# A change to a kernel

A Trainium2 kernel in Tile. Each change is traced through the code before it is run; then its result is given, and at the end why.

## The inputs

From the reference program:

~~~python
D_MODEL = 2048
BATCH = 1
SEQ = 256
DEPTH = 1
D_MIX = D_MODEL
A_HEADS = 4
A_HEAD_DIM = 128
A_VDIM = 2 * A_HEAD_DIM
A_WIDTH = A_HEADS * A_VDIM
Q_BLOCK = 128
M_HEADS = 4
M_QK_DIM = 128
M_VDIM = 256
M_WIDTH = M_HEADS * M_VDIM
M_CHUNK = 128
CONV_K = 4
GATE_CAP = 15.0
D_FF = 256 * ((8 * D_MODEL // 3 + 255) // 256)
EPS = 1e-6
SPLIT_SIZES = [
    A_HEADS * 2 * A_HEAD_DIM,
    A_HEADS * 2 * A_HEAD_DIM,
    A_WIDTH,
    M_HEADS * M_QK_DIM,
    M_HEADS * M_QK_DIM,
    M_WIDTH,
    M_WIDTH,
    M_HEADS,
    M_HEADS,
]
N_IN = sum(SPLIT_SIZES)
kernel_name = 'hymba_style_diffattn_mlstm_macaron'
_drawn_inputs = setup_inputs
def setup_inputs(seed: int = 0) -> dict:
    key = jax.random.key(seed)
    ks = jax.random.split(key, 24)
    f32 = jnp.float32
    def nrm(k, shape, scale):
        return jax.random.normal(k, shape, f32) * scale
    def gain(k, shape):
        return 1.0 + 0.02 * jax.random.normal(k, shape, f32)
    f_bias = jnp.linspace(3.0, 6.0, M_HEADS, dtype=f32)[None, :] + nrm(ks[13], (DEPTH, M_HEADS), 0.1)
    return {
        'x': nrm(ks[0], (BATCH, SEQ, D_MODEL), 1.0),
        'ffn1_norm': gain(ks[1], (DEPTH, D_MODEL)),
        'ffn1_w_gate': nrm(ks[2], (DEPTH, D_MODEL, D_FF), D_MODEL ** -0.5),
        'ffn1_w_up': nrm(ks[3], (DEPTH, D_MODEL, D_FF), D_MODEL ** -0.5),
        'ffn1_w_down': nrm(ks[4], (DEPTH, D_FF, D_MODEL), D_FF ** -0.5),
        'mix_norm': gain(ks[5], (DEPTH, D_MODEL)),
        'w_in': nrm(ks[6], (DEPTH, D_MODEL, N_IN), D_MODEL ** -0.5),
        'lam_q1': nrm(ks[7], (DEPTH, A_HEAD_DIM), 0.1),
        'lam_k1': nrm(ks[8], (DEPTH, A_HEAD_DIM), 0.1),
        'lam_q2': nrm(ks[9], (DEPTH, A_HEAD_DIM), 0.1),
        'lam_k2': nrm(ks[10], (DEPTH, A_HEAD_DIM), 0.1),
        'attn_head_norm': gain(ks[11], (DEPTH, A_HEADS, A_VDIM)),
        'conv_w': nrm(ks[12], (DEPTH, CONV_K, 1, 2 * M_HEADS * M_QK_DIM), CONV_K ** -0.5),
        'conv_b': nrm(ks[14], (DEPTH, 2 * M_HEADS * M_QK_DIM), 0.01),
        'b_igate': nrm(ks[15], (DEPTH, M_HEADS), 0.1),
        'b_fgate': f_bias,
        'mlstm_head_norm': gain(ks[16], (DEPTH, M_HEADS, M_VDIM)),
        'w_out': nrm(ks[17], (DEPTH, D_MIX, D_MODEL), D_MIX ** -0.5),
        'ffn2_norm': gain(ks[18], (DEPTH, D_MODEL)),
        'ffn2_w_gate': nrm(ks[19], (DEPTH, D_MODEL, D_FF), D_MODEL ** -0.5),
        'ffn2_w_up': nrm(ks[20], (DEPTH, D_MODEL, D_FF), D_MODEL ** -0.5),
        'ffn2_w_down': nrm(ks[21], (DEPTH, D_FF, D_MODEL), D_FF ** -0.5),
        'final_norm': gain(ks[22], (D_MODEL,)),
    }
def setup_inputs(seed=0):
    import zlib
    import numpy as np
    out = dict(_drawn_inputs(seed))
    spreads = {}
    factors = {'ffn1_norm': 5.133,
     'mix_norm': 2.869,
     'lam_k1': 3.802,
     'lam_q2': 3.709,
     'attn_head_norm': 142.518,
     'conv_b': 64.0,
     'b_igate': 200.0,
     'mlstm_head_norm': 188.994,
     'ffn2_norm': 28.343,
     'final_norm': 22.564}
    for name, (base, spread) in spreads.items():
        noise = np.random.default_rng([zlib.crc32(name.encode()), seed]).standard_normal(out[name].shape)
        drawn = base * np.exp(spread * noise) if base else spread * noise
        out[name] = __import__('jax').numpy.asarray(drawn.astype(out[name].dtype))
    for name, factor in factors.items():
        out[name] = (out[name] * factor).astype(out[name].dtype)
    return out
~~~

## The kernel

This version passes the check below. Parts that the changes do not touch are left out, as marked.

~~~python
import functools
import math
from contextlib import ExitStack
import concourse.bass as bass
import concourse.tile as tile
from concourse import mybir
from concourse._compat import with_exitstack
F32 = mybir.dt.float32
F32R = mybir.dt.float32r
BF16 = mybir.dt.bfloat16
AF = mybir.ActivationFunctionType
ALU = mybir.AluOpType
AX = mybir.AxisListType
PSUM = bass.MemoryType.PSUM
P = 128
D = 2048
S = 256
NT = S // P
KD = D // P
F = 5632
KF = F // P
CW = 512
NH = 4
DK = 128
VD = 256
EPS = 1e-6
CAP = 15.0
LAM_INIT = 0.8 - 0.6 * math.exp(0.0)
NEG = -1.0e30
UK = 2
NP = 4
PARTS = (4, 4, 3)
LK = 4
AHEAD = 400
XLATE = 75
WARM = 10
FLUSH = 3
G_FFN1, G_MIX, G_FFN2, G_CW, G_CB, G_ATT, G_ML = 0, 16, 32, 48, 80, 88, 96
N_PAR = 104
@with_exitstack
def tile_trunk_layer(ctx: ExitStack, tc: tile.TileContext, x, xt, par, bias_if, lamv, fnorm,
                     wg1, wu1, wd1, wqk0, wqk1, wqk2, win, wout, wg2, wu2, wd2, out):
    nc = tc.nc
    const = ctx.enter_context(tc.tile_pool(name="const", bufs=1))
    big = ctx.enter_context(tc.tile_pool(name="big", bufs=1))
    slots = ctx.enter_context(tc.tile_pool(name="slots", bufs=22))
    work = ctx.enter_context(tc.tile_pool(name="work", bufs=8))
    wr = ctx.enter_context(tc.tile_pool(name="wr", bufs=4))
    wrp = ctx.enter_context(tc.tile_pool(name="wrp", bufs=3))
    wsp = ctx.enter_context(tc.tile_pool(name="wsp", bufs=4))
    small = ctx.enter_context(tc.tile_pool(name="small", bufs=2))
    ps_acc = ctx.enter_context(tc.tile_pool(name="ps_acc", bufs=6, space=PSUM))
    ps_tr = ctx.enter_context(tc.tile_pool(name="ps_tr", bufs=2, space=PSUM))
    wqk = [wqk0, wqk1, wqk2]
    uid = [0]
    def nm(s):
        uid[0] += 1
        return f"{s}_{uid[0]}"
    prm = const.tile([P, N_PAR], F32, name="prm")
    nc.scalar.dma_start(prm, par)
    zeros = work.tile([P, CW], BF16, tag="w", name="zeros")
    nc.vector.memset(zeros, 0.0)
    touch = const.tile([1, 2], F32, name="touch")
    nc.vector.memset(touch, 0.0)
    nc.scalar.copy(touch[:, 0:1], touch[:, 1:2])
    warm = ps_tr.tile([P, CW], F32, tag="tr", name="warm")
    for _ in range(WARM):
        nc.tensor.matmul(warm, zeros[:, 0:P], zeros, start=True, stop=True)
    ident = const.tile([P, P], F32, name="ident")
    nc.gpsimd.memset(ident, 0.0)
    nc.gpsimd.affine_select(out=ident, in_=ident, compare_op=ALU.not_equal, fill=1.0, base=0,
                            pattern=[[-1, P]], channel_multiplier=1)
    ones = const.tile([P, P], F32, name="ones")
    nc.gpsimd.memset(ones, 1.0)
    upper = const.tile([P, P], F32, name="upper")
    nc.gpsimd.affine_select(out=upper, in_=ones, compare_op=ALU.is_ge, fill=0.0, base=0,
                            pattern=[[1, P]], channel_multiplier=-1)
    mhalf = const.tile([P, 8], F32, name="mhalf")
    nc.gpsimd.memset(mhalf, -0.5)
    ident_b = const.tile([P, P], BF16, name="ident_b")
    nc.vector.tensor_copy(ident_b, ident)
    mask_qk = const.tile([P, P], BF16, name="mask_qk")
# ... lines 83 to 85 left out
    mask_kq = const.tile([P, P], BF16, name="mask_kq")
# ... lines 87 to 89 left out
    nsel = const.tile([NH, NH, P], F32, name="nsel")
    nc.vector.tensor_scalar(nsel, ident[0:NH, 0:NH].unsqueeze(2).to_broadcast([NH, NH, P]),
                            -1.0, None, op0=ALU.mult)
    xres = big.tile([P, NT, D], F32, name="xres")
    def split_gain(src, gcol, hi, lo):
        nc.scalar.activation(hi, src, AF.Copy, scale=prm[:, gcol:gcol + 1])
        nc.vector.scalar_tensor_tensor(lo, src, prm[:, gcol:gcol + 1], hi.bitcast(F32),
                                       op0=ALU.mult, op1=ALU.subtract)
    def split(src, hi, lo):
        nc.scalar.copy(hi, src)
        nc.vector.tensor_tensor(out=lo, in0=src, in1=hi.bitcast(F32), op=ALU.subtract)
    def pair_tiles(pool, tag, shape):
        return (pool.tile(shape, F32R, tag=tag + "h", name=nm(tag + "h")),
                pool.tile(shape, F32R, tag=tag + "l", name=nm(tag + "l")))
    def load_w(src, pieces):
        raw = wr.tile([P, LK, src.shape[2]], F32, tag="raw", name=nm("raw"))
        with tc.high_priority(offset=AHEAD):
            o = 0
            for n in pieces:
                nc.sync.dma_start(raw[:, o:o + n, :], src[:, o:o + n, :])
                o += n
        return raw
    def split_w(raw, pieces):
        hi, lo = pair_tiles(wsp, "w", list(raw.shape))
        with tc.high_priority(offset=AHEAD):
            o = 0
            for n in pieces:
                split(raw[:, o:o + n, :], hi[:, o:o + n, :], lo[:, o:o + n, :])
                o += n
        return hi, lo
    def mm3(acc, lh, ll, rh, rl, first, last, on=False):
        nc.tensor.matmul(acc, lh, rh, start=first, stop=False, skip_group_check=on)
        nc.tensor.matmul(acc, lh, rl, start=False, stop=False, skip_group_check=on)
        nc.tensor.matmul(acc, ll, rh, start=False, stop=last, skip_group_check=on)
    def halves(xp, k, hb):
        if ("pair", k // 2) in xp:
            xh, xl = xp["pair", k // 2]
            i = 2 * (k % 2) + hb
            return xh[:, i, :], xl[:, i, :]
        xh, xl = xp[k // 4]
        sl = slice(hb * P, (hb + 1) * P)
        return xh[:, k % 4, sl], xl[:, k % 4, sl]
    pending = []
    def flush():
        for f in pending:
            f()
        pending.clear()
    def linear(xp, w, nk, last_units=1, ahead=None, in_pieces=False, w0=0):
        n = w.shape[3]
        accs = [ps_acc.tile([P, CW], F32, tag="acc", name=nm("acc"))[:, 0:n] for _ in range(NT)]
        def products(hb, u, rh, rl):
            for t in range(UK):
                k = u * UK + t
                mm3(accs[hb], *halves(xp, k, hb), rh[:, t, :], rl[:, t, :], k == 0, k == nk - 1)
        nu = nk // UK
        tail = []
        for u in range(nu):
            if u == FLUSH:
                flush()
            if ahead is not None and u % 2 == 0:
                ahead(u)
                ahead(u + 1)
            o = u * UK % LK
            if o == 0:
                raw = load_w(w[w0 + u * UK // LK],
                             (LK,) if not in_pieces else (UK, UK) if u else (1, 1, UK))
            rh, rl = split_w(raw[:, o:o + UK, :], (1, 1) if u == 0 and in_pieces else (UK,))
            products(0, u, rh, rl)
            if u < nu - last_units:
                products(1, u, rh, rl)
            else:
                tail.append((u, rh, rl))
        for t in tail:
            products(1, *t)
        return accs
    def rsq(ssum, n, div, name):
        v = small.tile([P, n], F32, tag="rsq_v", name=nm("rsqv"))
        nc.vector.tensor_scalar(v, ssum, 1.0 / div, EPS, op0=ALU.mult, op1=ALU.add)
        r = small.tile([P, n], F32, tag=name, name=nm(name))
        nc.gpsimd.tensor_tensor(out=r, in0=v, in1=mhalf[:, 0:n], op=ALU.pow)
        return r
    def square_sum(src, acc, scale=1.0):
        j = small.tile([P, CW], BF16, tag="junk", name=nm("junk"), bufs=1)
        nc.scalar.activation(j[:, 0:src.shape[-1]], src, AF.Square, scale=scale, accum_out=acc)
    def finish_norm(parts):
        tot = small.tile([P, NT], F32, tag="tot", name=nm("tot"))
        nc.vector.tensor_reduce(out=tot, in_=parts, axis=AX.X, op=ALU.add)
        return rsq(tot, NT, float(D), "rstd")
    def chunk_to_xt(c, gbase, xp, pairs=False):
        if not pairs:
            hi, lo = (slots.tile([P, 4, S], F32R, tag="s", name=nm("xt")) for _ in range(2))
            xp[c] = (hi, lo)
        for j in range(0, 4, 2):
            tr = ps_tr.tile([P, 2, S], F32, tag="tr", name=nm("tr"))
# ... lines 184 to 196 left out
    A1, B1, A2, B2, S1, S2, S3, S4 = range(8)
    def gained(src, gcol):
        g = slots.tile([P, 8, P], F32, tag="s", name=nm("xg"))
        for i in range(2):
            nc.scalar.activation(g[:, 2 * i:2 * i + 2, :].rearrange("p a b -> p (a b)"), src[:, i, :],
                                 AF.Copy, scale=prm[:, gcol + i:gcol + i + 1])
        return g
    def sum_tiles(xp, pair):
        xp["pair", pair] = tuple(slots.tile([P, 8, P], F32R, tag="s", name=nm("xs")) for _ in range(2))
        return xp["pair", pair]
    def sums(g):
        for o, a, b, op in ((S1, B1, B2, ALU.subtract), (S3, A1, B1, ALU.subtract),
                            (S2, S1, A1, ALU.subtract), (S4, A2, S2, ALU.add)):
            nc.vector.tensor_tensor(out=g[:, o, :], in0=g[:, a, :], in1=g[:, b, :], op=op)
    def residual(accs, c, scale, parts):
        for hb in range(NT):
            xs = xres[:, hb, c * CW:(c + 1) * CW]
            nc.vector.scalar_tensor_tensor(xs, accs[hb], scale, xs, op0=ALU.mult, op1=ALU.add)
            if parts is not None:
                square_sum(xs, parts[:, hb, c:c + 1])
    def hid_transposes(hs, hi, lo):
        for j in range(0, 4, 2):
            tr = ps_tr.tile([P, 2, S], F32, tag="tr", name=nm("tr"))
            for i in range(2):
                for hb in range(NT):
                    nc.tensor.transpose(tr[:, i, hb * P:(hb + 1) * P],
                                        hs[hb][:, (j + i) * P:(j + i + 1) * P], ident)
            split(tr, hi[:, j:j + 2, :], lo[:, j:j + 2, :])
    def wk(name):
        return work.tile([P, CW], F32, tag="w", name=nm(name))
    def gate(src, r):
        s = wk("sg")
        nc.scalar.activation(s, src, AF.Silu, scale=r)
        return s
    def gated(src, r, s):
        h = wk("hv")
        nc.vector.scalar_tensor_tensor(h, src, r, s, op0=ALU.mult, op1=ALU.mult)
        return h
    def soon(extra=40):
        return tc.high_priority(offset=AHEAD + extra)
    def paired(xp, wa, wb, nk, after_a):
        def bank():
            return ps_acc.tile([P, CW], F32, tag="acc", name=nm("acc"))
        def prod(acc, x, xi, w, wi, first, last, on=False):
            mm3(acc, x[0][:, xi, :], x[1][:, xi, :], w[0][:, wi, :], w[1][:, wi, :], first, last, on)
        def part(src, dst, i):
            split(src, dst[0][:, i, :], dst[1][:, i, :])
        def plain(w, k, accs, firsts, lasts, ons, hbs=(0, 1)):
            raw = wrp.tile([P, UK, CW], F32, tag="rawp", name=nm("rawp"))
            with tc.high_priority(offset=AHEAD):
                nc.sync.dma_start(raw, w[k // LK][:, k % LK:k % LK + UK, :])
            rh, rl = split_w(raw, (UK,))
            for hb in hbs:
                for t in range(UK):
                    mm3(accs[hb], *halves(xp, k + t, hb), rh[:, t, :], rl[:, t, :],
                        firsts[hb] and t == 0, lasts and t == UK - 1, ons[hb])
        raws = []
        n11, n21, p1, p7, p5, p6 = (bank() for _ in range(6))
        last = NP - 1
        late = None
        def late_p6(j, w, i):
            prod(p6, xp["pair", j], S2, w, i, j == 0, j == last)
        for j in range(NP):
            if j == 1:
                flush()
            x, k = xp["pair", j], 2 * j
            plain(wa, 2 * NP + k, (n11, n21), (j == 0,) * 2, False, (False,) * 2)
            raw = wr.tile([P, 4, CW], F32, tag="raw", name=nm("raw"))
            raws.append(raw)
            with tc.high_priority(offset=AHEAD):
                nc.sync.dma_start(raw[:, 0:2, :], wa[k // LK][:, k % LK:k % LK + 2, :])
                nc.sync.dma_start(raw[:, 2:4, :], wb[k // LK][:, k % LK:k % LK + 2, :])
                e = pair_tiles(wsp, "w", [P, 2, CW])
                part(raw[:, 0, :], e, 0)
                if late is not None:
                    part(late[:, 0, :], e, 1)
                    nc.gpsimd.dma_start(late[:, 0, :], late[:, 1, :], accum_op=ALU.add)
                nc.vector.tensor_tensor(out=raw[:, 0:4:2, :], in0=raw[:, 0:4:3, :],
                                        in1=raw[:, 2:3, :].to_broadcast([P, 2, CW]), op=ALU.add)
                f = pair_tiles(wsp, "w", [P, 2, CW])
                split(raw[:, 0:4:2, :], *f)
                nc.vector.tensor_tensor(out=raw[:, 0, :], in0=raw[:, 0, :], in1=raw[:, 3, :], op=ALU.add)
            prod(p1, x, A1, e, 0, j == 0, j == last)
            if late is not None:
                late_p6(j - 1, e, 1)
            prod(p7, x, S3, f, 1, j == 0, j == last)
            prod(p5, x, S1, f, 0, j == 0, j == last)
            late = raw
        with tc.high_priority(offset=AHEAD):
            e = pair_tiles(wsp, "w", [P, 2, CW])
            part(late[:, 0, :], e, 1)
            nc.gpsimd.dma_start(late[:, 0, :], late[:, 1, :], accum_op=ALU.add)
        late_p6(last, e, 1)
        u1, u2, u3, v = wk("u1"), wk("u2"), wk("u3"), wk("v")
        with soon():
            nc.scalar.copy(u1, p1)
            nc.vector.tensor_tensor(out=u2, in0=p6, in1=u1, op=ALU.add)
            nc.vector.tensor_tensor(out=u3, in0=p7, in1=u2, op=ALU.add)
            nc.vector.tensor_tensor(out=v, in0=p5, in1=u3, op=ALU.subtract)
        n12, n22 = p5, bank()
        def second(j):
            with tc.high_priority(offset=AHEAD):
                t = pair_tiles(wsp, "w", [P, 2, CW])
                split(raws[j][:, 0:2, :], *t)
            prod(n11, xp["pair", j], A2, t, 1, False, j == last)
            prod(n21, xp["pair", j], B2, t, 0, False, j == last)
        def third(j0):
            with tc.high_priority(offset=AHEAD):
                t = pair_tiles(wsp, "w", [P, 2, CW])
                for i in range(2):
                    part(raws[j0 + i][:, 3, :], t, i)
            for i in range(2):
                prod(n12, xp["pair", j0 + i], S4, t, i, False, False, True)
        def up(i, hbs=(0, 1)):
            plain(wb, 2 * NP + 2 * i, (n12, n22), (False, i == 0), i == NP - 1, (True, False), hbs)
        second(0)
        second(1)
        up(0)
        third(0)
        second(2)
        up(1)
        second(3)
        with soon():
            nc.vector.tensor_tensor(out=u1, in0=n11, in1=u1, op=ALU.add)
            nc.vector.tensor_tensor(out=u3, in0=n21, in1=u3, op=ALU.add)
            after_a([u1, u3])
        third(2)
        up(2)
        up(3)
        with soon():
            nc.vector.tensor_tensor(out=u2, in0=n12, in1=u2, op=ALU.subtract)
            nc.vector.tensor_tensor(out=v, in0=n22, in1=v, op=ALU.add)
        return [u2, v]
    def hidden(xp, rstd, wg, wu, chunks, first=None):
        hid = []
        for c in chunks:
            if c == 0 and first is not None:
                ag = linear(xp, wg[c], KD, ahead=first, in_pieces=True)
                r = rstd()
                sg = [gate(ag[hb], r[:, hb:hb + 1]) for hb in range(NT)]
                au = linear(xp, wu[c], KD)
            else:
                sg = []
                r = rstd()
                au = paired(xp, wg[c], wu[c], KD,
                            lambda ag: sg.extend(gate(ag[hb], r[:, hb:hb + 1]) for hb in range(NT)))
            with soon():
                hs = [gated(au[hb], r[:, hb:hb + 1], sg[hb]) for hb in range(NT)]
            hi = slots.tile([P, 4, S], F32R, tag="s", name=nm("hidh"))
            lo = slots.tile([P, 4, S], F32R, tag="s", name=nm("hidl"))
            pending.append(functools.partial(hid_transposes, hs, hi, lo))
            hid.append((hi, lo))
        return hid
    def ffn(xp, rstd, wg, wu, wd, finish, first=None):
        done = 0
        for part, n in enumerate(PARTS):
            hid = hidden(xp, rstd, wg, wu, range(done, done + n), first)
            for c in range(4):
                finish(c, functools.partial(linear, dict(enumerate(hid)), wd[c], n * 4, w0=done), part,
                       part == len(PARTS) - 1)
            done += n
    xp1 = {}
    gs = []
    def load_xt(u):
        k = u * UK
        c, o = k // 4, k % 4
        raw = slots.tile([P, UK, S], F32, tag="s", name=nm("xraw"))
        with tc.high_priority(offset=AHEAD):
            nc.sync.dma_start(raw, xt[:, k:k + UK, :])
            if u < NP:
                hi, lo = sum_tiles(xp1, u)
                for t in range(UK):
                    sl = slice(2 * t, 2 * t + 2)
                    split_gain(raw[:, t, :], G_FFN1 + k + t, hi[:, sl, :].rearrange("p a b -> p (a b)"),
                               lo[:, sl, :].rearrange("p a b -> p (a b)"))
                gs.append((raw, u, hi, lo))
            else:
                if o == 0:
                    xp1[c] = tuple(slots.tile([P, 4, S], F32R, tag="s", name=nm("xt")) for _ in range(2))
                hi, lo = xp1[c]
                for t in range(UK):
                    split_gain(raw[:, t, :], G_FFN1 + k + t, hi[:, o + t, :], lo[:, o + t, :])
        if u >= KD // UK - NP:
            raw, u0, hi, lo = gs.pop(0)
            g = gained(raw, G_FFN1 + u0 * UK)
            sums(g)
            split(g[:, 4:8, :], hi[:, 4:8, :], lo[:, 4:8, :])
        if u >= KD // UK - NT:
            hb = u - (KD // UK - NT)
            with tc.high_priority(offset=AHEAD - XLATE):
                nc.sync.dma_start(xres[:, hb, :], x[hb * P:(hb + 1) * P, :])
    parts1 = small.tile([P, NT, 4], F32, tag="parts", name="parts1")
    r1 = {}
    def rstd1():
        if not r1:
            for hb in range(NT):
                for c in range(4):
                    square_sum(xres[:, hb, c * CW:(c + 1) * CW], parts1[:, hb, c:c + 1])
            r1[0] = finish_norm(parts1)
        return r1[0]
    def mixt(shape, dt=F32, name="mx"):
        if math.prod(shape[1:]) <= 2 * (VD + 1):
            return work.tile(shape, dt, tag="w", name=nm(name))
        return slots.tile(shape, dt, tag="s", name=nm(name))
    parts2 = small.tile([P, NT, 4], F32, tag="parts", name="parts2")
    xp2 = {}
    def finish1(c, product, part, last):
        accs = product()
        residual(accs, c, 0.5, parts2 if last else None)
        if last:
            pending.append(functools.partial(chunk_to_xt, c, G_MIX, xp2))
    ffn(xp1, rstd1, wg1, wu1, wd1, finish1, first=load_xt)
    bif = const.tile([P, 8], F32, name="bif")
# ... lines 410 to 413 left out
    lsum = const.tile([P, 2], F32, name="lsum")
    nc.vector.tensor_reduce(out=lsum, in_=lv[:, 0:2, :], axis=AX.X, op=ALU.add)
    lexp = const.tile([P, 2], F32, name="lexp")
    nc.scalar.activation(lexp, lsum, AF.Exp)
    nlam = const.tile([P, 1], F32, name="nlam")
    nc.vector.tensor_tensor(out=nlam, in0=lexp[:, 1:2], in1=lexp[:, 0:1], op=ALU.subtract)
    nc.vector.tensor_scalar(nlam, nlam, -LAM_INIT, None, op0=ALU.add)
    gatt = const.tile([P, 8], F32, name="gatt")
    nc.vector.tensor_scalar(gatt, prm[:, G_ATT:G_ATT + 8], 1.0 - LAM_INIT, None, op0=ALU.mult)
    rm = {}
    def rstd2():
        if not rm:
            rm[0] = finish_norm(parts2)
        return rm[0]
    def evac(accs, dst):
        r = rstd2()
        for hb in range(NT):
            nc.scalar.activation(dst[hb], accs[hb], AF.Copy, scale=r[:, hb:hb + 1])
    def col_transposes(srcs, nct):
        t = mixt([P, nct, S], name="colT")
        def run():
            for j in range(0, nct, 2):
                tr = ps_tr.tile([P, 2, S], F32, tag="tr", name=nm("tr"))
                for i in range(2):
                    for hb in range(NT):
                        nc.tensor.transpose(tr[:, i, hb * P:(hb + 1) * P],
                                            srcs[hb][:, (j + i) * P:(j + i + 1) * P], ident)
                nc.scalar.copy(t[:, j:j + 2, :], tr)
        pending.append(run)
        return t
    def proj_T(c):
        accs = linear(xp2, win[c], KD)
        t = mixt([P, NT, CW], name="pj")
        evac(accs, [t[:, hb, :] for hb in range(NT)])
        return col_transposes([t[:, hb, :] for hb in range(NT)], 4)
    def conv_silu(src, i0):
        acc = mixt([P, NH, S], name="cv")
        for h in range(NH):
# ... lines 452 to 463 left out
    gp = const.tile([P, NT, 8], F32, name="gp")
    done = 0
    for c, w in enumerate(wqk):
        accs = linear(xp2, w, KD)
# ... lines 468 to 476 left out
        def run(t=t, nct=nct, done=done):
            for j in range(nct):
                i = done + j
                tr = ps_tr.tile([P, S], F32, tag="tr", name=nm("tr"))
                for hb in range(NT):
                    nc.tensor.transpose(tr[:, hb * P:(hb + 1) * P], t[:, hb, j * P:(j + 1) * P], ident)
                nc.scalar.copy(mT[i // NH][:, i % NH, :], tr)
# ... lines 484 to 488 left out
    def ct(shape, name):
        return const.tile(shape, F32, name=name)
# ... lines 491 to 515 left out
    mb = ps_acc.tile([P, CW], F32, tag="acc", name="mb")
# ... lines 517 to 529 left out
    mg = ps_acc.tile([P, CW], F32, tag="acc", name="mg")
    for hb in range(NT):
# ... lines 532 to 547 left out
    mm = ps_acc.tile([P, CW], F32, tag="acc", name="mmc")
    for hb in range(NT):
# ... lines 550 to 560 left out
        accs = linear(xp2, win[j], KD)
        for hb in range(NT):
# ... lines 563 to 568 left out
    for h in range(NH):
        rr = ps_acc.tile([P, CW], F32, tag="acc", name=nm("rr"))
# ... lines 571 to 578 left out
        st = ps_acc.tile([P, CW], F32, tag="acc", name=nm("st"))
# ... lines 580 to 583 left out
    def proj_tok(c0):
        ts = [mixt([P, 2, CW], name="pt") for _ in range(NT)]
        for j in range(2):
            accs = linear(xp2, win[c0 + j], KD)
            evac(accs, [ts[hb][:, j, :] for hb in range(NT)])
        return [t.rearrange("p a b -> p (a b)") for t in ts]
    den8 = ct([P, NT, NH], "den8")
    hms = [mixt([P, NH, VD], name="hm") for _ in range(NT)]
    for h in range(NH):
        for hb in range(NT):
            ps = ps_acc.tile([P, CW], F32, tag="acc", name=nm("num"))
# ... lines 595 to 609 left out
    for hb in range(NT):
# ... lines 611 to 623 left out
    for h in range(NH):
        q, k, o = qT[h // 2], kT[h // 2], 2 * (h % 2)
        mx = small.tile([P, 4], F32, tag="amx", name=nm("amx"))
        sm = small.tile([P, 4], F32, tag="asm", name=nm("asm"))
        e = mixt([P, 2, 3 * P], name="aexp")
        for hb in range(NT):
            n = (hb + 1) * P
            ps = ps_acc.tile([P, 2, S], F32, tag="acc", name=nm("sc"))
# ... lines 632 to 644 left out
        for hb in range(NT):
            n = (hb + 1) * P
            nl = small.tile([P, 1], F32, tag="nl", name=nm("nl"))
# ... lines 648 to 652 left out
        tr = ps_tr.tile([P, CW], F32, tag="tr", name=nm("tr"))
# ... lines 654 to 658 left out
    yT = []
    def y_tiles():
        yT.append((mixt([P, 4, S], F32R, "yh"), mixt([P, 4, S], F32R, "yl")))
        return yT[-1]
    def y_transposes(halves, kt, gain):
        hi, lo = yT[kt // 4]
        tr = ps_tr.tile([P, 2, S], F32, tag="tr", name=nm("tr"))
# ... lines 666 to 676 left out
    for h in range(NH):
        if h % 2 == 0:
            y_tiles()
        ps = ps_acc.tile([P, NT, VD], F32, tag="acc", name=nm("av"))
# ... lines 681 to 684 left out
        ss = small.tile([P, NT], F32, tag="ssa", name=nm("ssa"))
        for hb in range(NT):
# ... lines 687 to 689 left out
        for hb in range(NT):
            nc.vector.tensor_scalar(y[:, hb, :], ps[:, hb, :], ra[:, hb:hb + 1], None, op0=ALU.mult)
        pending.append(functools.partial(y_transposes, [y[:, hb, :] for hb in range(NT)], 2 * h, gatt))
    r = rstd2()
    for j in range(2):
        accs = linear(xp2, win[8 + j], KD)
        y_tiles()
        sg = mixt([P, NT, CW], name="og")
        for hb in range(NT):
            nc.scalar.activation(sg[:, hb, :], accs[hb], AF.Sigmoid, scale=r[:, hb:hb + 1])
        for i in range(2):
            h = 2 * j + i
            y = mixt([P, NT, VD], name="yb")
            for hb in range(NT):
                n = hb * NH + h
                nc.vector.scalar_tensor_tensor(y[:, hb, :], hms[hb][:, h, :], fm[:, n:n + 1],
                                               sg[:, hb, i * VD:(i + 1) * VD],
                                               op0=ALU.mult, op1=ALU.mult)
            pending.append(functools.partial(y_transposes, [y[:, hb, :] for hb in range(NT)], 8 + 2 * h,
                                             prm[:, G_ML:G_ML + 8]))
    parts3 = small.tile([P, NT, 4], F32, tag="parts", name="parts3")
    xp3 = {}
    for c in range(4):
        accs = linear(yT, wout[c], KD)
        residual(accs, c, 1.0, parts3)
        pending.append(functools.partial(chunk_to_xt, c, G_FFN2, xp3, c < NP // 2))
    r3 = {}
    def rstd3():
        if not r3:
            r3[0] = finish_norm(parts3)
        return r3[0]
    fn = []
    parts4 = [small.tile([P, 4], F32, tag=f"parts4{hb}", name=f"parts4{hb}") for hb in range(NT)]
    def store(hb):
        tot = small.tile([P, 1], F32, tag="tot4", name=nm("tot"))
        nc.vector.tensor_reduce(out=tot, in_=parts4[hb], axis=AX.X, op=ALU.add)
        r = rsq(tot, 1, float(D), "rstd4")
        for c in (1, 0, 3, 2):
            xs = xres[:, hb, c * CW:(c + 1) * CW]
            if c == 0 or c == 2:
                nc.scalar.activation(xs, xs, AF.Copy, scale=r)
            elif c == 1:
                nc.vector.tensor_scalar(xs, xs, r, None, op0=ALU.mult)
            else:
                nc.vector.scalar_tensor_tensor(xs, xs, r, fn[1][:, 1, :], op0=ALU.mult, op1=ALU.mult)
            (nc.sync if c % 2 else nc.scalar).dma_start(out[hb * P:(hb + 1) * P, c * CW:(c + 1) * CW], xs)
    def finish2(c, product, part, last):
        if not last:
            residual(product(), c, 0.5, None)
            return
        if not fn:
            fn.extend(slots.tile([P, 2, CW], F32, tag="s", name=nm("fn")) for _ in range(2))
            for i in range(2):
                nc.scalar.dma_start(fn[i], fnorm[i * 1024:(i + 1) * 1024].partition_broadcast(P))
        accs = product(last_units=3 if c == 3 else 1)
        for hb in range(NT):
            xs = xres[:, hb, c * CW:(c + 1) * CW]
            nc.vector.scalar_tensor_tensor(xs, accs[hb], 0.5, xs, op0=ALU.mult, op1=ALU.add)
            square_sum(xs, parts4[hb][:, c:c + 1])
            if c < 3:
                nc.vector.tensor_tensor(out=xs, in0=xs, in1=fn[c // 2][:, c % 2, :], op=ALU.mult)
            else:
                store(hb)
    ffn(xp3, rstd3, wg2, wu2, wd2, finish2)
def kernel(**inputs):
    import numpy as np
    import concourse.bacc as bacc
    from concourse.bass_utils import run_bass_kernel_spmd
    a = {k: np.asarray(v) for k, v in inputs.items()}
    def chunks(w, cw=CW):
        k, n = w.shape
        return np.ascontiguousarray(
            w.reshape(k // (LK * P), LK, P, n // cw, cw).transpose(3, 0, 2, 1, 4))
    x = np.ascontiguousarray(a["x"][0])
    win = a["w_in"][0]
    rows = [a["ffn1_norm"][0].reshape(16, P), a["mix_norm"][0].reshape(16, P),
            a["ffn2_norm"][0].reshape(16, P), a["conv_w"][0].reshape(32, P),
            a["conv_b"][0].reshape(8, P), a["attn_head_norm"][0].reshape(8, P),
            a["mlstm_head_norm"][0].reshape(8, P)]
    arrays = {
        "x": x,
        "xt": np.ascontiguousarray(x.reshape(S, KD, P).transpose(2, 1, 0)),
        "par": np.ascontiguousarray(np.concatenate(rows, axis=0).T),
        "bias_if": np.concatenate([a["b_igate"][0], a["b_fgate"][0]]),
        "lamv": np.concatenate([a["lam_q1"][0], a["lam_q2"][0], a["lam_k1"][0], a["lam_k2"][0]]),
        "fnorm": np.ascontiguousarray(a["final_norm"]),
        "wg1": chunks(a["ffn1_w_gate"][0]),
        "wu1": chunks(a["ffn1_w_up"][0]),
        "wd1": chunks(a["ffn1_w_down"][0]),
        "wqk0": chunks(np.concatenate([win[:, 6144:], win[:, 3072:3456]], axis=1), 392)[0],
        "wqk1": chunks(win[:, 3456:3840], 384)[0],
        "wqk2": chunks(win[:, 3840:4096], 256)[0],
        "win": chunks(np.concatenate([win[:, 4096:5120], win[:, 0:3072], win[:, 5120:6144]], axis=1)),
        "wout": chunks(a["w_out"][0]),
        "wg2": chunks(a["ffn2_w_gate"][0]),
        "wu2": chunks(a["ffn2_w_up"][0]),
        "wd2": chunks(a["ffn2_w_down"][0]),
    }
    nc = bacc.Bacc("TRN2", target_bir_lowering=False, num_devices=1)
    feed, args = {}, []
    for name, v in arrays.items():
        feed[f"in_{name}_dram"] = v
        args.append(nc.dram_tensor(f"in_{name}_dram", v.shape, mybir.dt.from_np(v.dtype),
                                   kind="ExternalInput").ap())
    args.append(nc.dram_tensor("out_0_dram", (S, D), F32, kind="ExternalOutput").ap())
    with tile.TileContext(nc) as tc:
        tile_trunk_layer(tc, *args)
    r = run_bass_kernel_spmd(nc, [feed], core_ids=[0])
    return r.results[0]["out_0_dram"].reshape(1, S, D)
~~~

## The check

Each version is built for the chip and then run in the instruction-level simulator with its race detector on. The run must end, and the outputs must be finite and agree with the reference within bounds. A version can fail by a data race, a semaphore race, a deadlock, NaN or inf, wrong values, a read of memory that it has not written, or a refusal by the build. The simulator fills memory that was never written with NaN and refuses most reads of bytes that still belong to an earlier tile. Tile gives a tile its slot at its first write; tiles of one tag take their slots in the order in which the code first writes them, while other ready work may be reordered; a deadlock over slots is found when the kernel is built.

## Change 1, to the kernel above

~~~diff
--- before.py
+++ after.py
@@ -34,6 +34,7 @@
 AHEAD = 400
 XLATE = 75
 WARM = 10
+LAST_UNITS = 3
 FLUSH = 3
 G_FFN1, G_MIX, G_FFN2, G_CW, G_CB, G_ATT, G_ML = 0, 16, 32, 48, 80, 88, 96
 N_PAR = 104
@@ -43,10 +44,10 @@
     nc = tc.nc
     const = ctx.enter_context(tc.tile_pool(name="const", bufs=1))
     big = ctx.enter_context(tc.tile_pool(name="big", bufs=1))
-    slots = ctx.enter_context(tc.tile_pool(name="slots", bufs=22))
+    slots = ctx.enter_context(tc.tile_pool(name="slots", bufs=20))
     work = ctx.enter_context(tc.tile_pool(name="work", bufs=8))
     wr = ctx.enter_context(tc.tile_pool(name="wr", bufs=4))
-    wrp = ctx.enter_context(tc.tile_pool(name="wrp", bufs=3))
+    wrp = ctx.enter_context(tc.tile_pool(name="wrp", bufs=5))
     wsp = ctx.enter_context(tc.tile_pool(name="wsp", bufs=4))
     small = ctx.enter_context(tc.tile_pool(name="small", bufs=2))
     ps_acc = ctx.enter_context(tc.tile_pool(name="ps_acc", bufs=6, space=PSUM))
@@ -134,9 +135,15 @@
         for f in pending:
             f()
         pending.clear()
-    def linear(xp, w, nk, last_units=1, ahead=None, in_pieces=False, w0=0):
+    def load_unit(w, k):
+        raw = wrp.tile([P, UK, CW], F32, tag="rawp", name=nm("rawp"))
+        with tc.high_priority(offset=AHEAD):
+            nc.sync.dma_start(raw, w[k // LK][:, k % LK:k % LK + UK, :])
+        return raw
+    def units(accs, xp, w, nk, last_units=1, ahead=None, in_pieces=False, w0=0,
+              fine=False):
         n = w.shape[3]
-        accs = [ps_acc.tile([P, CW], F32, tag="acc", name=nm("acc"))[:, 0:n] for _ in range(NT)]
+        accs += [ps_acc.tile([P, CW], F32, tag="acc", name=nm("acc"))[:, 0:n] for _ in range(NT)]
         def products(hb, u, rh, rl):
             for t in range(UK):
                 k = u * UK + t
@@ -150,17 +157,27 @@
                 ahead(u)
                 ahead(u + 1)
             o = u * UK % LK
-            if o == 0:
-                raw = load_w(w[w0 + u * UK // LK],
-                             (LK,) if not in_pieces else (UK, UK) if u else (1, 1, UK))
-            rh, rl = split_w(raw[:, o:o + UK, :], (1, 1) if u == 0 and in_pieces else (UK,))
+            if fine:
+                rh, rl = split_w(load_unit(w, w0 * LK + u * UK), (UK,))
+            else:
+                if o == 0:
+                    raw = load_w(w[w0 + u * UK // LK],
+                                 (LK,) if not in_pieces else (UK, UK) if u else (1, 1, UK))
+                rh, rl = split_w(raw[:, o:o + UK, :], (1, 1) if u == 0 and in_pieces else (UK,))
             products(0, u, rh, rl)
             if u < nu - last_units:
                 products(1, u, rh, rl)
             else:
                 tail.append((u, rh, rl))
+            if u < nu - 1:
+                yield
         for t in tail:
             products(1, *t)
+        yield
+    def linear(xp, w, nk, **kw):
+        accs = []
+        for _ in units(accs, xp, w, nk, **kw):
+            pass
         return accs
     def rsq(ssum, n, div, name):
         v = small.tile([P, n], F32, tag="rsq_v", name=nm("rsqv"))
@@ -234,126 +251,138 @@
         return h
     def soon(extra=40):
         return tc.high_priority(offset=AHEAD + extra)
-    def paired(xp, wa, wb, nk, after_a):
-        def bank():
-            return ps_acc.tile([P, CW], F32, tag="acc", name=nm("acc"))
-        def prod(acc, x, xi, w, wi, first, last, on=False):
-            mm3(acc, x[0][:, xi, :], x[1][:, xi, :], w[0][:, wi, :], w[1][:, wi, :], first, last, on)
-        def part(src, dst, i):
-            split(src, dst[0][:, i, :], dst[1][:, i, :])
-        def plain(w, k, accs, firsts, lasts, ons, hbs=(0, 1)):
-            raw = wrp.tile([P, UK, CW], F32, tag="rawp", name=nm("rawp"))
-            with tc.high_priority(offset=AHEAD):
-                nc.sync.dma_start(raw, w[k // LK][:, k % LK:k % LK + UK, :])
-            rh, rl = split_w(raw, (UK,))
-            for hb in hbs:
+    def bank():
+        return ps_acc.tile([P, CW], F32, tag="acc", name=nm("acc"))
+    class Paired:
+        def __init__(self, xp, wa, wb, nk):
+            self.xp, self.wa, self.wb, self.nk = xp, wa, wb, nk
+            self.raws = []
+        def prod(self, acc, j, xi, w, wi, first, last, on=False):
+            xh, xl = self.xp["pair", j]
+            mm3(acc, xh[:, xi, :], xl[:, xi, :], w[0][:, wi, :], w[1][:, wi, :], first, last, on)
+        def first(self):
+            self.p1, self.p6, self.p7, self.p5 = (bank() for _ in range(4))
+            for j in range(NP):
+                k = 2 * j
+                raw = wr.tile([P, 4, CW], F32, tag="raw", name=nm("raw"))
+                self.raws.append(raw)
+                at, end = j == 0, j == NP - 1
+                with tc.high_priority(offset=AHEAD):
+                    nc.sync.dma_start(raw[:, 0:2, :], self.wa[k // LK][:, k % LK:k % LK + 2, :])
+                    nc.sync.dma_start(raw[:, 2:4, :], self.wb[k // LK][:, k % LK:k % LK + 2, :])
+                    f = pair_tiles(wsp, "w", [P, 2, CW])
+                    sums = wrp.tile([P, 2, CW], F32, tag="rawp", name=nm("sums"))
+                    nc.vector.tensor_tensor(out=sums, in0=raw[:, 0:4:3, :],
+                                            in1=raw[:, 2:3, :].to_broadcast([P, 2, CW]), op=ALU.add)
+                    nc.scalar.copy(raw[:, 2, :], sums[:, 0, :])
+                    nc.gpsimd.dma_start(raw[:, 2, :], raw[:, 3, :], accum_op=ALU.add)
+                    e = pair_tiles(wsp, "w", [P, 2, CW])
+                    split(sums, *f)
+                    split(raw[:, 0:3:2, :], *e)
+                self.prod(self.p5, j, S1, f, 0, at, end)
+                self.prod(self.p7, j, S3, f, 1, at, end)
+                self.prod(self.p1, j, A1, e, 0, at, end)
+                self.prod(self.p6, j, S2, e, 1, at, end)
+                with tc.high_priority(offset=AHEAD):
+                    nc.gpsimd.dma_start(raw[:, 2, :], raw[:, 1, :], accum_op=ALU.add)
+                yield
+        def combine(self):
+            u1, u2, u3 = wk("u1"), wk("u2"), wk("u3")
+            p1, p5, p6, p7 = self.p1, self.p5, self.p6, self.p7
+            with soon():
+                nc.scalar.copy(u1, p1)
+                nc.vector.tensor_tensor(out=u2, in0=p6, in1=u1, op=ALU.add)
+                nc.vector.tensor_tensor(out=p7, in0=p7, in1=u2, op=ALU.add)
+                nc.scalar.copy(u3, p7)
+                nc.vector.tensor_tensor(out=p6, in0=p5, in1=u3, op=ALU.subtract)
+                nc.vector.tensor_tensor(out=p5, in0=p5, in1=u2, op=ALU.subtract)
+        def plain(self, w, i, accs):
+            k = 2 * NP + UK * i
+            rh, rl = split_w(load_unit(w, k), (UK,))
+            for hb in range(NT):
                 for t in range(UK):
-                    mm3(accs[hb], *halves(xp, k + t, hb), rh[:, t, :], rl[:, t, :],
-                        firsts[hb] and t == 0, lasts and t == UK - 1, ons[hb])
-        raws = []
-        n11, n21, p1, p7, p5, p6 = (bank() for _ in range(6))
-        last = NP - 1
-        late = None
-        def late_p6(j, w, i):
-            prod(p6, xp["pair", j], S2, w, i, j == 0, j == last)
-        for j in range(NP):
-            if j == 1:
-                flush()
-            x, k = xp["pair", j], 2 * j
-            plain(wa, 2 * NP + k, (n11, n21), (j == 0,) * 2, False, (False,) * 2)
-            raw = wr.tile([P, 4, CW], F32, tag="raw", name=nm("raw"))
-            raws.append(raw)
-            with tc.high_priority(offset=AHEAD):
-                nc.sync.dma_start(raw[:, 0:2, :], wa[k // LK][:, k % LK:k % LK + 2, :])
-                nc.sync.dma_start(raw[:, 2:4, :], wb[k // LK][:, k % LK:k % LK + 2, :])
-                e = pair_tiles(wsp, "w", [P, 2, CW])
-                part(raw[:, 0, :], e, 0)
-                if late is not None:
-                    part(late[:, 0, :], e, 1)
-                    nc.gpsimd.dma_start(late[:, 0, :], late[:, 1, :], accum_op=ALU.add)
-                nc.vector.tensor_tensor(out=raw[:, 0:4:2, :], in0=raw[:, 0:4:3, :],
-                                        in1=raw[:, 2:3, :].to_broadcast([P, 2, CW]), op=ALU.add)
-                f = pair_tiles(wsp, "w", [P, 2, CW])
-                split(raw[:, 0:4:2, :], *f)
-                nc.vector.tensor_tensor(out=raw[:, 0, :], in0=raw[:, 0, :], in1=raw[:, 3, :], op=ALU.add)
-            prod(p1, x, A1, e, 0, j == 0, j == last)
-            if late is not None:
-                late_p6(j - 1, e, 1)
-            prod(p7, x, S3, f, 1, j == 0, j == last)
-            prod(p5, x, S1, f, 0, j == 0, j == last)
-            late = raw
-        with tc.high_priority(offset=AHEAD):
-            e = pair_tiles(wsp, "w", [P, 2, CW])
-            part(late[:, 0, :], e, 1)
-            nc.gpsimd.dma_start(late[:, 0, :], late[:, 1, :], accum_op=ALU.add)
-        late_p6(last, e, 1)
-        u1, u2, u3, v = wk("u1"), wk("u2"), wk("u3"), wk("v")
-        with soon():
-            nc.scalar.copy(u1, p1)
-            nc.vector.tensor_tensor(out=u2, in0=p6, in1=u1, op=ALU.add)
-            nc.vector.tensor_tensor(out=u3, in0=p7, in1=u2, op=ALU.add)
-            nc.vector.tensor_tensor(out=v, in0=p5, in1=u3, op=ALU.subtract)
-        n12, n22 = p5, bank()
-        def second(j):
-            with tc.high_priority(offset=AHEAD):
-                t = pair_tiles(wsp, "w", [P, 2, CW])
-                split(raws[j][:, 0:2, :], *t)
-            prod(n11, xp["pair", j], A2, t, 1, False, j == last)
-            prod(n21, xp["pair", j], B2, t, 0, False, j == last)
-        def third(j0):
-            with tc.high_priority(offset=AHEAD):
-                t = pair_tiles(wsp, "w", [P, 2, CW])
+                    mm3(accs[hb], *halves(self.xp, k + t, hb), rh[:, t, :], rl[:, t, :],
+                        False, k + t == self.nk - 1, True)
+        def second(self):
+            n11, n21, n12 = self.p1, self.p7, self.p5
+            def bare(j):
+                with tc.high_priority(offset=AHEAD):
+                    t = pair_tiles(wsp, "w", [P, 2, CW])
+                    split(self.raws[j][:, 1:3, :], *t)
+                self.prod(n11, j, A2, t, 0, False, False, True)
+                self.prod(n21, j, B2, t, 1, False, False, True)
+            def upper(j0):
+                with tc.high_priority(offset=AHEAD):
+                    t = pair_tiles(wsp, "w", [P, 2, CW])
+                    for i in range(2):
+                        split(self.raws[j0 + i][:, 3, :], t[0][:, i, :], t[1][:, i, :])
                 for i in range(2):
-                    part(raws[j0 + i][:, 3, :], t, i)
-            for i in range(2):
-                prod(n12, xp["pair", j0 + i], S4, t, i, False, False, True)
-        def up(i, hbs=(0, 1)):
-            plain(wb, 2 * NP + 2 * i, (n12, n22), (False, i == 0), i == NP - 1, (True, False), hbs)
-        second(0)
-        second(1)
-        up(0)
-        third(0)
-        second(2)
-        up(1)
-        second(3)
-        with soon():
-            nc.vector.tensor_tensor(out=u1, in0=n11, in1=u1, op=ALU.add)
-            nc.vector.tensor_tensor(out=u3, in0=n21, in1=u3, op=ALU.add)
-            after_a([u1, u3])
-        third(2)
-        up(2)
-        up(3)
-        with soon():
-            nc.vector.tensor_tensor(out=u2, in0=n12, in1=u2, op=ALU.subtract)
-            nc.vector.tensor_tensor(out=v, in0=n22, in1=v, op=ALU.add)
-        return [u2, v]
-    def hidden(xp, rstd, wg, wu, chunks, first=None):
+                    self.prod(n12, j0 + i, S4, t, i, False, False, True)
+            bare(0)
+            self.plain(self.wa, 0, (n11, n21))
+            flush()
+            bare(1)
+            upper(0)
+            self.plain(self.wa, 1, (n11, n21))
+            bare(2)
+            self.plain(self.wa, 2, (n11, n21))
+            bare(3)
+            upper(2)
+            self.plain(self.wa, 3, (n11, n21))
+            return [n11, n21]
+        def third(self):
+            for i in range(NP):
+                self.plain(self.wb, i, (self.p5, self.p6))
+                yield
+    def weave(main, other, n):
+        for _ in main:
+            for _ in range(n):
+                next(other, None)
+        for _ in other:
+            pass
+    def hidden(xp, rstd, wg, wu, chunks, other, first=None):
         hid = []
+        def inner(ag, au):
+            r = rstd()
+            sg = [gate(ag[hb], r[:, hb:hb + 1]) for hb in range(NT)]
+            hi = slots.tile([P, 4, S], F32R, tag="s", name=nm("hidh"))
+            lo = slots.tile([P, 4, S], F32R, tag="s", name=nm("hidl"))
+            hid.append((hi, lo))
+            def end():
+                with soon():
+                    hs = [gated(au[hb], r[:, hb:hb + 1], sg[hb]) for hb in range(NT)]
+                pending.append(functools.partial(hid_transposes, hs, hi, lo))
+            return end
         for c in chunks:
             if c == 0 and first is not None:
-                ag = linear(xp, wg[c], KD, ahead=first, in_pieces=True)
-                r = rstd()
-                sg = [gate(ag[hb], r[:, hb:hb + 1]) for hb in range(NT)]
-                au = linear(xp, wu[c], KD)
-            else:
-                sg = []
-                r = rstd()
-                au = paired(xp, wg[c], wu[c], KD,
-                            lambda ag: sg.extend(gate(ag[hb], r[:, hb:hb + 1]) for hb in range(NT)))
-            with soon():
-                hs = [gated(au[hb], r[:, hb:hb + 1], sg[hb]) for hb in range(NT)]
-            hi = slots.tile([P, 4, S], F32R, tag="s", name=nm("hidh"))
-            lo = slots.tile([P, 4, S], F32R, tag="s", name=nm("hidl"))
-            pending.append(functools.partial(hid_transposes, hs, hi, lo))
-            hid.append((hi, lo))
+                ag, au = linear(xp, wg[c], KD, ahead=first, in_pieces=True), []
+                other = (units(au, xp, wu[c], KD, fine=True), inner(ag, au), 2)
+                continue
+            p = Paired(xp, wg[c], wu[c], KD)
+            stream, end, n = other
+            weave(p.first(), stream, n)
+            p.combine()
+            end()
+            other = (p.third(), inner(p.second(), (p.p5, p.p6)), 1)
+        for _ in other[0]:
+            pass
+        other[1]()
         return hid
-    def ffn(xp, rstd, wg, wu, wd, finish, first=None):
+    def ffn(xp, rstd, wg, wu, wd, finish, other, first=None):
         done = 0
         for part, n in enumerate(PARTS):
-            hid = hidden(xp, rstd, wg, wu, range(done, done + n), first)
+            hid = hidden(xp, rstd, wg, wu, range(done, done + n), other, first)
+            last = part == len(PARTS) - 1
             for c in range(4):
-                finish(c, functools.partial(linear, dict(enumerate(hid)), wd[c], n * 4, w0=done), part,
-                       part == len(PARTS) - 1)
+                accs = []
+                stream = units(accs, dict(enumerate(hid)), wd[c], n * 4, w0=done,
+                               last_units=LAST_UNITS if c == 3 and last else 1,
+                               fine=c == 3 and not last)
+                other = (stream, functools.partial(finish, c, accs, last), n // 2)
+                if last or c < 3:
+                    for _ in stream:
+                        pass
+                    other[1]()
             done += n
     xp1 = {}
     gs = []
@@ -400,12 +429,11 @@
         return slots.tile(shape, dt, tag="s", name=nm(name))
     parts2 = small.tile([P, NT, 4], F32, tag="parts", name="parts2")
     xp2 = {}
-    def finish1(c, product, part, last):
-        accs = product()
+    def finish1(c, accs, last):
         residual(accs, c, 0.5, parts2 if last else None)
         if last:
             pending.append(functools.partial(chunk_to_xt, c, G_MIX, xp2))
-    ffn(xp1, rstd1, wg1, wu1, wd1, finish1, first=load_xt)
+    ffn(xp1, rstd1, wg1, wu1, wd1, finish1, None, first=load_xt)
     bif = const.tile([P, 8], F32, name="bif")
     nc.scalar.dma_start(bif, bias_if.partition_broadcast(P))
     lv = mixt([P, 4, P], name="lv")
@@ -709,10 +737,16 @@
                                              prm[:, G_ML:G_ML + 8]))
     parts3 = small.tile([P, NT, 4], F32, tag="parts", name="parts3")
     xp3 = {}
-    for c in range(4):
-        accs = linear(yT, wout[c], KD)
+    def finish_out(c, accs):
         residual(accs, c, 1.0, parts3)
         pending.append(functools.partial(chunk_to_xt, c, G_FFN2, xp3, c < NP // 2))
+    for c in range(4):
+        accs = []
+        stream = units(accs, yT, wout[c], KD, fine=c == 3)
+        if c < 3:
+            for _ in stream:
+                pass
+            finish_out(c, accs)
     r3 = {}
     def rstd3():
         if not r3:
@@ -733,15 +767,14 @@
             else:
                 nc.vector.scalar_tensor_tensor(xs, xs, r, fn[1][:, 1, :], op0=ALU.mult, op1=ALU.mult)
             (nc.sync if c % 2 else nc.scalar).dma_start(out[hb * P:(hb + 1) * P, c * CW:(c + 1) * CW], xs)
-    def finish2(c, product, part, last):
+    def finish2(c, accs, last):
         if not last:
-            residual(product(), c, 0.5, None)
+            residual(accs, c, 0.5, None)
             return
         if not fn:
             fn.extend(slots.tile([P, 2, CW], F32, tag="s", name=nm("fn")) for _ in range(2))
             for i in range(2):
                 nc.scalar.dma_start(fn[i], fnorm[i * 1024:(i + 1) * 1024].partition_broadcast(P))
-        accs = product(last_units=3 if c == 3 else 1)
         for hb in range(NT):
             xs = xres[:, hb, c * CW:(c + 1) * CW]
             nc.vector.scalar_tensor_tensor(xs, accs[hb], 0.5, xs, op0=ALU.mult, op1=ALU.add)
@@ -750,7 +783,7 @@
                 nc.vector.tensor_tensor(out=xs, in0=xs, in1=fn[c // 2][:, c % 2, :], op=ALU.mult)
             else:
                 store(hb)
-    ffn(xp3, rstd3, wg2, wu2, wd2, finish2)
+    ffn(xp3, rstd3, wg2, wu2, wd2, finish2, (stream, functools.partial(finish_out, 3, accs), 2), None)
 def kernel(**inputs):
     import numpy as np
     import concourse.bacc as bacc
~~~

### Trace

1. The diff, hunk by hunk.
 - Constants: `LAST_UNITS = 3` added.
 - Pools: `slots` 22 to 20, `wrp` 3 to 5.
 - `load_unit` added; `linear` becomes the generator `units` with a draining wrapper; `fine` loads through tag `rawp` instead of `raw`.
 - `paired` becomes class `Paired` (`first`, `combine`, `second`, `third`), with four `acc` banks reused as accumulators and `sums` in tag `rawp`.
 - `weave`, `hidden` and `ffn` carry an unfinished stream `other` into the next chunk.
 - `finish1` and `finish2` take `accs`; wout chunk 3 becomes a stream handed to the second ffn.

2. Space. One `s` slot is 8·128·4 = 4096 bytes per partition, and one `rawp` slot is 2·512·4 = 4096. Minus two and plus two cancel, so the total does not grow.

3. Does `first` compute the right weight sums? Per j, raw rows are a0, a1, b0, b1. `sums` takes rows 0 and 3 plus row 2: a0+b0 and b1+b0. Then `nc.scalar.copy(raw[:, 2, :], sums[:, 0, :])` followed by the DMA add of row 3 makes row 2 = a0+b0+b1. `split(raw[:, 0:3:2, :], *e)` gives e = (a0, a0+b0+b1), and f = (a0+b0, b0+b1). The later DMA adds row 1, making row 2 = a0+a1+b0+b1. The removed code fed the same operands: p1 took a0, p7 took b0+b1, p5 took a0+b0, p6 took a0+b0+b1. These match.

4. Do the outputs come out right? S1 = B1−B2, S3 = A1−B1, S2 = S1−A1, S4 = A2+S2. `combine` sets u2 = p6+p1, p7 = p7+u2, p6 = p5−u3 with u3 the new p7, and p5 = p5−u2. Expand p5−u2 + S4·b1: the b0 coefficient is S1−S2 = A1; the b1 coefficient is −S2+S4 = A2; the a0 coefficient is S1−S2−A1 = 0. That is the hb 0 up-product. For p7 + B2·(a0+a1+b0+b1): a0 gives A1+S2+B2 = B1, a1 gives B2, b0 gives S2+S3+B2 = 0, and b1 the same 0. For p6: b0 gives S1−S2−S3 = B1, b1 gives −S2−S3 = B2, a0 gives S1−S2−A1 = 0. n11 = A1·a0 + A2·a1. In `bare`, t is rows 1:3, so index 0 is a1 (for A2) and index 1 is the full sum (for B2). All four are correct.

5. Do matmuls add onto banks that VectorE rewrote? Each bank first had `start=True` at j = 0 over its full 512 columns and 128 partitions, so every bit is set. The Trainium skill's PSUM page says VectorE writes neither set nor clear the bits, and a matmul without the first flag adds where the bit is set. `second` and `plain` pass `False` for first and `True` for the group-check skip. The seeds are therefore kept. Each `combine` instruction has one PSUM tensor input and writes fp32, which that page allows.

6. Orders inside `combine` and `first`. u1 copies p1 before `bare(0)` adds to it; p6 is read for u2 before it is overwritten; p5 is read for p6 before its own update. Row 2 of raw is read by the VectorE add, then copied over, accumulated, split, accumulated again, and split in `bare`. All are accesses of one Tile tile, whose read-after-write and write-after-read dependencies Tile turns into waits, DMA completions included.

7. PSUM slots, six `acc`. At a steady chunk the old p5 and p6 stay live for `third`, while old p1 and p7 go free after the two `gate` reads. The new first writes go p5, p7, p1, p6: two free slots, then the two gated ones. The gates depend on nothing from the new chunk. For chunk 0 of ffn1, ag holds two, the new four make six, and au's two wait for the gates of ag. Those need only rstd1, hence `xres`. No cycle.

8. Can `raw` (four slots) block? `self.raws` holds all four until `upper(0)`. Any woven stream calling `load_w` would need a fifth. Woven streams are wu[0] (`fine=True`), down c = 3 of a non-last part (`fine=c == 3 and not last`), wout 3 (`fine=c == 3`) and `third` (through `load_unit`). All use `rawp`. For w0 = 4, u = 3, `load_unit` gets k = 22, giving w[5] rows 2:4; the coarse path gives w[4+6//4] = w[5], offset 2. Equal. In `rawp`, each tile is freed by its own split, and `wh`/`wl` are freed by products earlier in code order, so five and four slots suffice.

9. Loop counts. wu[0]: eight units, two per `first` yield, four yields, with the final `yield` coming after the tail products. Down with n = 4: eight units, n//2 = 2. `third`: four at one each. `weave` drains any remainder before `end()`. `accs += [...]` extends the caller's list in place, so `inner(ag, au)` sees au filled.

10. Are transposes emitted before use? After `end()`, hid transposes sit in `pending`; `second` flushes after the first plain. The last chunk of a part is flushed at u = 3 of down c = 0, before its first use at u = 6 (n = 4) or u = 4 (n = 3). For xp3, pairs 0–3 come from chunks 0 and 1, flushed during wout 1 and 2. Chunk 2 is flushed at u = 3 of the woven wout 3. Chunk 3 is appended by `finish_out` in `end()` and flushed in `second` after `plain(self.wa, 0, ...)`, which reads only k = 8, 9 (xp[2]); xp[3] first serves at k = 12. `rstd3` is called in `inner`, after `finish_out(3)`, so parts3 is complete.

11. Are 20 `s` slots enough? In an ffn: eight pair tiles, four xt tiles and eight hid tiles are exactly 20. The next part's hid tiles are first written in the flush of its second paired chunk (or of `second`), after down c = 3 has ended, so the old eight can go free. In loading, the first g comes at 4 raws + 8 + 1 + 2 + 1 = 16, and raws then retire. At the ffn2 start: yT 8, pairs 8 and xp3[2] 2 make 18; xp3[3] follows the last yT use. Near the end of the mixer, xp2 8 + yT 8 + hms 2 + og 1 = 19 even if all were live at once.

12. `w` tag, eight slots: sg 2, u 3, hv 2 are seven live; the previous hv pair is flushed before the next sg is written. Names: the local `sums` and `upper` shadow only inside methods, and every method name used from the enclosing function is defined there. `finish2` uses `accs`; `LAST_UNITS` is applied only at c = 3 of the last part, as 3 was before.

13. Weighing. No fault followed from a step. The riskiest new access is accumulation onto p5, p6 and p7 after VectorE writes, closed by `start=first` at j = 0 together with `False` in `plain` and `bare`. The remaining doubt is `bufs=20` during the partly unprinted mixer lines. The forecast is that the version passes.

Verdict before the run: it passes the check (chance of passing: 82 in 100).

### Result

The version passed the check.

## Why change 1 passed

A near version deadlocked:

~~~text
DeadlockException: Deadlock detected!
Tile rawp_136_797 (needed by I-798, InstDMACopy from kernel.py::294) is waiting for a slot of tag 'rawp' of pool 'wrp' (bufs=3); all of that tag's slots are held by rawp_115_675, rawp_124_729, rawp_129_757.
Tile raw_103_618 (needed by I-619, InstDMACopy from kernel.py::110) is waiting for a slot of tag 'raw' of pool 'wr' (bufs=4); all of that tag's slots are held by raw_66_406, raw_78_469, raw_88_530, raw_98_591.
If the tiles on a line above must be live at the same time, raise bufs= for their tag or give some of them another tag.
  line 821, in kernel: with tile.TileContext(nc) as tc:
~~~

From that version to this one (the hunks that bear on the fault; 2 others are left out):

~~~diff
--- before.py
+++ after.py
@@ -45,8 +45,8 @@
     const = ctx.enter_context(tc.tile_pool(name="const", bufs=1))
     big = ctx.enter_context(tc.tile_pool(name="big", bufs=1))
-    slots = ctx.enter_context(tc.tile_pool(name="slots", bufs=22))
+    slots = ctx.enter_context(tc.tile_pool(name="slots", bufs=20))
     work = ctx.enter_context(tc.tile_pool(name="work", bufs=8))
     wr = ctx.enter_context(tc.tile_pool(name="wr", bufs=4))
-    wrp = ctx.enter_context(tc.tile_pool(name="wrp", bufs=3))
+    wrp = ctx.enter_context(tc.tile_pool(name="wrp", bufs=5))
     wsp = ctx.enter_context(tc.tile_pool(name="wsp", bufs=4))
     small = ctx.enter_context(tc.tile_pool(name="small", bufs=2))
@@ -136,5 +136,11 @@
             f()
         pending.clear()
-    def units(accs, xp, w, nk, last_units=1, ahead=None, in_pieces=False, w0=0):
+    def load_unit(w, k):
+        raw = wrp.tile([P, UK, CW], F32, tag="rawp", name=nm("rawp"))
+        with tc.high_priority(offset=AHEAD):
+            nc.sync.dma_start(raw, w[k // LK][:, k % LK:k % LK + UK, :])
+        return raw
+    def units(accs, xp, w, nk, last_units=1, ahead=None, in_pieces=False, w0=0,
+              fine=False):
         n = w.shape[3]
         accs += [ps_acc.tile([P, CW], F32, tag="acc", name=nm("acc"))[:, 0:n] for _ in range(NT)]
@@ -152,8 +158,11 @@
                 ahead(u + 1)
             o = u * UK % LK
-            if o == 0:
-                raw = load_w(w[w0 + u * UK // LK],
-                             (LK,) if not in_pieces else (UK, UK) if u else (1, 1, UK))
-            rh, rl = split_w(raw[:, o:o + UK, :], (1, 1) if u == 0 and in_pieces else (UK,))
+            if fine:
+                rh, rl = split_w(load_unit(w, w0 * LK + u * UK), (UK,))
+            else:
+                if o == 0:
+                    raw = load_w(w[w0 + u * UK // LK],
+                                 (LK,) if not in_pieces else (UK, UK) if u else (1, 1, UK))
+                rh, rl = split_w(raw[:, o:o + UK, :], (1, 1) if u == 0 and in_pieces else (UK,))
             products(0, u, rh, rl)
             if u < nu - last_units:
@@ -351,5 +357,5 @@
             if c == 0 and first is not None:
                 ag, au = linear(xp, wg[c], KD, ahead=first, in_pieces=True), []
-                other = (units(au, xp, wu[c], KD), inner(ag, au), 2)
+                other = (units(au, xp, wu[c], KD, fine=True), inner(ag, au), 2)
                 continue
             p = Paired(xp, wg[c], wu[c], KD)
@@ -371,5 +377,6 @@
                 accs = []
                 stream = units(accs, dict(enumerate(hid)), wd[c], n * 4, w0=done,
-                               last_units=LAST_UNITS if c == 3 and last else 1)
+                               last_units=LAST_UNITS if c == 3 and last else 1,
+                               fine=c == 3 and not last)
                 other = (stream, functools.partial(finish, c, accs, last), n // 2)
                 if last or c < 3:
@@ -736,5 +743,5 @@
     for c in range(4):
         accs = []
-        stream = units(accs, yT, wout[c], KD)
+        stream = units(accs, yT, wout[c], KD, fine=c == 3)
         if c < 3:
             for _ in stream:
~~~

The weak place is `weave`. `Paired.first` writes one `raw` tile per trip and keeps all four in `self.raws` until `bare` and `upper` have read them, in `second`. Tag `raw` has four slots.

In the near version the woven stream used `load_w`, also tag `raw`. At two units per trip it loads once per trip, so writes alternate: Paired, stream, through four trips. Stream tiles go free after their splits, but the fourth stream load comes when four Paired tiles are held. That fits `raw_103_618` waiting behind four held tiles; likely the `wu[c]` stream, since the message does not name it.

The cycle closes through `wsp`. Tiles of one tag are first written in code order, so the `w` pairs of `second` come after those of the blocked stream split. The `rawp` tiles that `plain` loaded early cannot be split either, which likely gives the first line of the message: three held, a fourth waiting.

Here `fine=True`, `fine=c == 3 and not last` and `fine=c == 3` send every woven stream through `load_unit` to tag `rawp`, where each tile is freed by its own split. Whether `bufs=3` would still do was not run. The earlier kernel ran no `load_w` stream inside `paired`.

On a chip. No chip run of this version is shown, and a pass in the simulator leaves that open.

The trace in hindsight. The forecast was right. Step 8 decided it: it saw that `self.raws` fills all four `raw` slots, that a woven `load_w` "would need a fifth", and that each woven stream is fine; the near run shows just that failure. Its index recount holds: 4·4 + 3·2 = 22, so `w[5]`, rows 2:4. One clause of step 12 is false: 3 was not used before at c = 3 of the last part in both ffns. The old `finish1` called `product()` with the default of 1, and only `finish2` passed 3; now `ffn` applies `LAST_UNITS` in the first ffn too. That only moves two more units of hb 1 products to the end, with at most three `w` pairs held of four, so the forecast does not depend on it. The other steps hold. Step 11 rested partly on left-out mixer lines; its printed sums, 16, 18, 19 and 20, recount correctly. The pass settles its open doubt about `bufs=20` for this build.

To carry over. When a stream is woven into a loop that keeps every buffer of a tag until a later phase, count the stream's loads of that tag as well, and check whether the phase that frees the buffers needs another tag's slots after the blocked load.
